# A change to a kernel

A Trainium2 kernel in Tile. Each change is traced through the code before it is run; then its result is given, and at the end why.

## The inputs

From the reference program:

~~~python
D_MODEL = 2048
BATCH = 1
SEQ = 256
DEPTH = 1
GRID_W = 64
EPS = 1e-6
ROPE_THETA = 10000.0
DA_HEADS = 4
DA_HEAD_DIM = 128
DA_WIDTH = DA_HEADS * 2 * DA_HEAD_DIM
Q_BLOCK = 128
NA_HEADS = 8
NA_HEAD_DIM = 128
NA_WIDTH = NA_HEADS * NA_HEAD_DIM
NA_KH_MAX = 8
NA_KW = 16
D_FF = 4 * D_MODEL
N_BRANCHES = 2
IN_SPLITS = [DA_WIDTH, DA_WIDTH, DA_WIDTH, NA_WIDTH, NA_WIDTH, NA_WIDTH, N_BRANCHES * D_MODEL]
IN_COLS = sum(IN_SPLITS)
kernel_name = "hybrid_diffattn_neighattn_gated_encoder"
_drawn_inputs = setup_inputs
def setup_inputs(seed: int = 0) -> dict:
    key = jax.random.key(seed)
    ks = jax.random.split(key, 20)
    f32 = jnp.float32
    def nrm(k, shape, scale):
        return jax.random.normal(k, shape, f32) * scale
    def gain(k, n):
        return 1.0 + 0.05 * jax.random.normal(k, (DEPTH, n), f32)
    return {
        "x": jax.random.normal(ks[0], (BATCH, SEQ, D_MODEL), f32),
        "w_in": nrm(ks[1], (DEPTH, D_MODEL, IN_COLS), D_MODEL ** -0.5),
        "w_branch_a": nrm(ks[2], (DEPTH, DA_WIDTH, D_MODEL), DA_WIDTH ** -0.5),
        "w_branch_b": nrm(ks[3], (DEPTH, NA_WIDTH, D_MODEL), NA_WIDTH ** -0.5),
        "w_out": nrm(ks[4], (DEPTH, D_MODEL, D_MODEL), D_MODEL ** -0.5),
        "norm_mix_pre": gain(ks[5], D_MODEL),
        "norm_mix_post": gain(ks[6], D_MODEL),
        "norm_mlp_pre": gain(ks[7], D_MODEL),
        "norm_mlp_post": gain(ks[8], D_MODEL),
        "lam_q1": nrm(ks[9], (DEPTH, DA_HEAD_DIM), 0.1),
        "lam_k1": nrm(ks[10], (DEPTH, DA_HEAD_DIM), 0.1),
        "lam_q2": nrm(ks[11], (DEPTH, DA_HEAD_DIM), 0.1),
        "lam_k2": nrm(ks[12], (DEPTH, DA_HEAD_DIM), 0.1),
        "subln_w": gain(ks[13], 2 * DA_HEAD_DIM),
        "na_rpb": nrm(ks[14], (DEPTH, NA_HEADS, 2 * NA_KH_MAX - 1, 2 * NA_KW - 1), 0.1),
        "w_up": nrm(ks[15], (DEPTH, D_MODEL, D_FF), D_MODEL ** -0.5),
        "w_down": nrm(ks[16], (DEPTH, D_FF, D_MODEL), D_FF ** -0.5),
    }
def setup_inputs(seed=0):
    import zlib
    import numpy as np
    out = dict(_drawn_inputs(seed))
    spreads = {}
    factors = {'na_rpb': 3.514}
    for name, (base, spread) in spreads.items():
        noise = np.random.default_rng([zlib.crc32(name.encode()), seed]).standard_normal(out[name].shape)
        drawn = base * np.exp(spread * noise) if base else spread * noise
        out[name] = __import__('jax').numpy.asarray(drawn.astype(out[name].dtype))
    for name, factor in factors.items():
        out[name] = (out[name] * factor).astype(out[name].dtype)
    return out
~~~

## The kernel

This version passes the check below. Parts that the changes do not touch are left out, as marked.

~~~python
from contextlib import ExitStack, nullcontext
from functools import partial
import numpy as np
import concourse.bass as bass
import concourse.tile as tile
from concourse import mybir
from concourse.masks import make_identity
from concourse._compat import with_exitstack
F32 = mybir.dt.float32
F32R = mybir.dt.float32r
AF = mybir.ActivationFunctionType
ALU = mybir.AluOpType
AX = mybir.AxisListType
P = 128
D = 2048
T = 256
KD = D // P
DFF = 4 * D
HD = 128
EPS = 1e-6
LAMBDA_INIT = 0.8 - 0.6 * float(np.exp(-0.3 * 0))
SCALE = HD**-0.5
GRID_W = 64
NA_KW = 16
NEG = -1e30
NMM = 4
QA, KA, VA, QN, KN, VN, GA, GB = 0, 1024, 2048, 3072, 4096, 5120, 6144, 8192
TC = dict(schedule_with_timeline_sim=True)
@with_exitstack
def encoder_layer(ctx: ExitStack, tc: tile.TileContext, a, out):
    nc = tc.nc
    PSUM = bass.MemoryType.PSUM
    const = ctx.enter_context(tc.tile_pool(name="const", bufs=1))
    pages = ctx.enter_context(tc.tile_pool(name="pages", bufs=27))
    wp = ctx.enter_context(tc.tile_pool(name="wp", bufs=3))
    tiny = ctx.enter_context(tc.tile_pool(name="tiny", bufs=8))
    dram = ctx.enter_context(tc.tile_pool(name="dram", bufs=1, space=bass.MemoryType.DRAM))
    temps = ctx.enter_context(ExitStack())
    tmp = temps.enter_context(tc.tile_pool(name="tmp", bufs=6))
    mm = ctx.enter_context(tc.tile_pool(name="mm", bufs=NMM, space=PSUM))
    ms = ctx.enter_context(tc.tile_pool(name="ms", bufs=8 - NMM, space=PSUM))
    def page(shape, dt, name):
        return pages.tile(shape, dt, tag="pg", name=name)
    def t1k(name):
        return tmp.tile([P, T], F32, tag="t1k", name=name)
    def t2k(name, dt=F32):
        return tmp.tile([P, 2, T], dt, tag="t2k", name=name, bufs=7)
    def bank(name, big=False):
        if big:
            return mm.tile([P, 512], F32, tag="mm", name=name)
        return ms.tile([P, 512], F32, tag="ms", name=name)
    def small(w, name):
        return tiny.tile([P, w], F32, tag=f"s{w}", name=name)
    def junk512(n):
        return tmp.tile([P, 2, T], F32, tag="t2k", name=n, bufs=7)
    def along_tokens(r, b, name):
        ps = bank(f"{name}_p")
        for t in range(2):
            dg = t1k(f"{name}_d{t}")
            nc.vector.tensor_scalar_mul(dg[:, :P], ident, r[:, t : t + 1])
            nc.tensor.matmul(ps[:, t * P : (t + 1) * P], ones, dg[:, :P], start=True, stop=True)
        nc.scalar.copy(b, ps[:, :T])
    def inv_rms(ss, n, name, r=None):
        w = ss.shape[1]
        ms_ = small(w, f"{name}_m")
        nc.vector.tensor_scalar(ms_, ss, 1.0 / n, EPS, op0=ALU.mult, op1=ALU.add)
        if r is None:
            r = small(w, f"{name}_r")
        nc.gpsimd.tensor_tensor(r, ms_, expo[:, :w], op=ALU.pow)
        return r
    last_load = [None]
    def load(src, k0, nk, c0, cw, name):
        raw = wp.tile([P, nk, cw], F32, tag="raw", name=f"{name}_w")
        view = src[k0 * P : (k0 + nk) * P, c0 : c0 + cw].rearrange("(k p) c -> p k c", p=P)
        last_load[0] = nc.sync.dma_start(raw, view).ins
        return raw
    def split(raw, name, pieces=2, after=()):
        _, nk, cw = raw.shape
        hi = wp.tile([P, nk, cw], F32R, tag="hi", name=f"{name}_h")
        lo = wp.tile([P, nk, cw], F32R, tag="lo", name=f"{name}_l")
# ... lines 81 to 91 left out
        return hi, lo
    def weight(src, k0, nk, c0, cw, name, after=()):
        return split(load(src, k0, nk, c0, cw, name), name, after=after)
    g_pre = const.tile([P, KD], F32, name="g_pre")
    nc.scalar.dma_start(g_pre, a["g_mix_pre"])
    ident = const.tile([P, P], F32, name="ident")
    make_identity(nc, ident)
    expo = const.tile([P, 4], F32, name="expo")
    nc.gpsimd.memset(expo, -0.5)
    ones = const.tile([P, P], F32, name="ones")
# ... lines 102 to 106 left out
    for i in range(4):
# ... lines 108 to 110 left out
        if i == 0:
            raw = wp.tile([P, 4, 512], F32, tag="raw", name="first0_w")
# ... lines 113 to 123 left out
    g_mlp = const.tile([P, KD], F32, name="g_mlp")
    subln = const.tile([P, 2], F32, name="subln")
    cosT = const.tile([P, T], F32, name="cosT")
    sinT = const.tile([P, T], F32, name="sinT")
    lq = t2k("lq").rearrange("p a (b d) -> p (a b) d", d=HD)
    mask = const.tile([P, GRID_W], F32, name="mask")
    def small_inputs():
        nc.sync.dma_start(cosT, a["cosT"])
        nc.sync.dma_start(sinT, a["sinT"])
        for i, n in enumerate(("lam_q1", "lam_k1", "lam_q2", "lam_k2")):
            nc.sync.dma_start(lq[:, i], a[n].partition_broadcast(P))
        nc.sync.dma_start(subln, a["subln"])
        nc.sync.dma_start(mask, a["mask"])
        nc.sync.dma_start(g_mlp, a["g_mlp_pre"])
# ... lines 138 to 140 left out
    def advance(n):
        if chores:
            with tc.issue_after(last_load[0]):
                chores.pop(0)()
        for _ in range(n):
            if pending:
                g = pending.pop(0)
                if next(g, None):
                    pending.append(g)
    def wgroup(src, c0, act, nk, evac, name, first=(), hook=None, mid=None, after={}, k_first=False, inner=None):
        ps = [bank(f"{name}_p{b}", True) for b in range(4)]
        def product(b, k, w):
            hi, lo = w
            cs = slice(b * P, (b + 1) * P)
            mv = act(k)
            nc.tensor.matmul(ps[b], hi[:, k % 4, cs], mv, start=(k == 0), stop=False)
            nc.tensor.matmul(
                ps[b][:, :T], lo[:, k % 4, cs], mv[:, :T], start=False, stop=(k == nk - 1)
            )
        for ch in range(nk // 4):
            ks = range(ch * 4, ch * 4 + 4)
            order = hook(ch) if hook else None
            advance(pace[0])
            if ch < len(first):
                w = split(first[ch], f"{name}_{ch}", 4 if ch == 0 else 2, order)
            else:
                w = weight(src, ch * 4, 4, c0, 512, f"{name}_{ch}", [after.get(ch, ())] * 2)
            if k_first and ch == 0:
                last = None
                for k in ks:
                    last = (inner(k) if inner else None) or last
                    with tc.issue_after(last) if last else nullcontext():
                        for b in range(4):
                            product(b, k, w)
            else:
                for b in range(4):
                    for k in ks:
                        product(b, k, w)
                    if ch == nk // 4 - 1:
                        if mid and b == 0:
                            mid()
                        evac(b, ps[b])
    def agroup(src, c0, stat, nk, evac, name, tail=1, between=None):
        ps = [bank(f"{name}_p{t}", True) for t in range(2)]
        def product(t, k, w):
            hi, lo = w
            sh, sl = stat(k, t)
            nc.tensor.matmul(ps[t], sh, hi[:, k % 4], start=(k == 0), stop=False)
            nc.tensor.matmul(ps[t], sh, lo[:, k % 4], start=False, stop=False)
            nc.tensor.matmul(ps[t], sl, hi[:, k % 4], start=False, stop=(k == nk - 1))
        n = nk // 4
        for ch in range(n - tail):
            advance(pace[0])
            w = weight(src, ch * 4, 4, c0, 512, f"{name}_{ch}")
            for t in range(2):
                for k in range(ch * 4, ch * 4 + 4):
                    product(t, k, w)
        advance(pace[0])
        ws = [weight(src, ch * 4, 4, c0, 512, f"{name}_{ch}") for ch in range(n - tail, n)]
        for t in range(2):
            last = None
            for i, k in enumerate(range((n - tail) * 4, nk)):
                if t and between:
                    last = between(i) or last
                with tc.issue_after(last) if last else nullcontext():
                    product(t, k, ws[i // 4])
            evac(t, ps[t])
    def halves(ps, name):
        r = t1k(f"{name}_r")
        nc.scalar.copy(r, ps[:, T:])
        s = t1k(f"{name}_s")
        nc.vector.tensor_add(s, ps[:, :T], r)
        return s
# ... lines 214 to 234 left out
    rx = const.tile([P, 2], F32, name="rx")
    rxb = const.tile([P, T], F32, name="rxb")
    rxs = const.tile([P, 2], F32, name="rxs")
    lam = const.tile([P, 1], F32, name="lam")
    subs = const.tile([P, 2], F32, name="subs")
    bias = []
    NR = 7
    W = 2 * GRID_W - 1
    skew = dram.tile([8 * NR, GRID_W, W], F32, name="skew")
    ssx = const.tile([P, 8], F32, name="ssx")
    def row_scales():
        sx = small(2, "sx")
        nc.vector.tensor_reduce(sx, ssx.rearrange("p (t h) -> p t h", h=4), axis=AX.X, op=ALU.add)
        inv_rms(sx, D, "rx", rx)
        along_tokens(rx, rxb, "rxb")
        nc.vector.tensor_scalar_mul(rxs, rx, SCALE)
        nc.vector.tensor_mul(cosT, cosT, rxb)
        nc.vector.tensor_mul(sinT, sinT, rxb)
    def head_constants():
        lv = t2k("lv")
        lpv = lv[:, 0].rearrange("p (c d) -> p c d", c=2)
        nc.vector.tensor_mul(lpv, lq[:, 0::2], lq[:, 1::2])
        ls = small(2, "ls")
        nc.vector.tensor_reduce(ls, lpv, axis=AX.X, op=ALU.add)
        le = small(2, "le")
        nc.scalar.activation(le, ls, AF.Exp)
        nc.vector.scalar_tensor_tensor(
            lam, le[:, 0:1], LAMBDA_INIT, le[:, 1:2], op0=ALU.add, op1=ALU.subtract
        )
        nc.vector.tensor_scalar_mul(subs, subln, 1.0 - LAMBDA_INIT)
    def skew_write(h):
        nc.sync.dma_start(
            skew[h * NR : (h + 1) * NR].rearrange("r c j -> c r j"),
            a["rpbp"][h].partition_broadcast(GRID_W),
        )
# ... lines 270 to 282 left out
    def x_squares(i):
        for t in range(2):
            j = junk512("jx0").rearrange("p a b -> p (a b)")
            nc.scalar.activation(
                j, xp[i][:, t], AF.Square, accum_out=ssx[:, t * 4 + i : t * 4 + i + 1]
            )
    def postlude():
        with tc.issue_after(last_load[0]):
            small_inputs()
        row_scales()
        head_constants()
    def prelude(ch):
        acts = x_parts(0) if ch == 0 else None
        if ch < 3:
            x_parts(ch + 1)
        if ch >= 2:
            x_squares(ch - 2)
        if ch == 3:
            x_squares(2)
            x_squares(3)
        return [[]] + [acts[i : i + 1] for i in range(3)] if ch == 0 else None
    oT = {}
    def parts(dst, at, src):
        hi, lo = dst
        nc.scalar.copy(hi[at], src)
        nc.vector.tensor_sub(lo[at], src, hi[at].bitcast(F32))
    def product3(ps, stat, s_at, mov, m_at, start, stop):
        for i, (sp, mp) in enumerate(((0, 0), (0, 1), (1, 0))):
            nc.tensor.matmul(
                ps, stat[sp][s_at], mov[mp][m_at], start=start and i == 0, stop=stop and i == 2
            )
    def rope_evac(dst):
        def evac(b, ps):
            s = halves(ps, "rope")
            u = t1k("rope_u")
            nc.vector.tensor_mul(u[0:64], s[64:128], sinT[64:128])
            nc.vector.tensor_mul(u[64:128], s[0:64], sinT[0:64])
            nc.vector.tensor_mul(s, s, cosT)
            nc.vector.tensor_add(s, s, u)
            parts(dst, (slice(None), b), s)
        return evac
    def plain_evac(dst):
        def evac(b, ps):
            parts(dst, (slice(None), b), halves(ps, "pl"))
        return evac
    def scaled_evac(dst):
        def evac(b, ps):
            s = halves(ps, "sc")
            nc.vector.tensor_mul(s, s, rxb)
            parts(dst, (slice(None), b), s)
        return evac
    def v_evac(dst):
        hi, lo = dst
        def evac(t, ps):
            r = rx[:, t : t + 1]
            nc.scalar.activation(hi[:, t], ps, AF.Copy, scale=r)
            nc.vector.scalar_tensor_tensor(
                lo[:, t], ps, r, hi[:, t].bitcast(F32), op0=ALU.mult, op1=ALU.subtract
            )
        return evac
    def p_transposed(p, name):
        pt = bank(f"{name}_pt")
        for kt in range(2):
            for t in range(2):
                nc.tensor.transpose(
                    pt[:, kt * T + t * P : kt * T + (t + 1) * P],
                    p[:, t, kt * P : (kt + 1) * P],
                    ident,
                )
        r = [t2k(f"{name}_pT{i}", F32R) for i in range(2)]
        parts(r, slice(None), pt.rearrange("p (k q) -> p k q", k=2))
        return r
    def diff_head(h, qT, kT, v, hl):
        p = t2k(f"dp{h}")
        for t in range(2):
            s = bank(f"ds{h}{t}")
            for c in range(2):
                product3(
# ... lines 361 to 364 left out
                    (slice(None), hl * 2 + c),
                    True,
                    True,
                )
            nb = small(2, f"dnb{h}{t}")
            nc.vector.tensor_reduce(
                nb, s.rearrange("p (c k) -> p c k", c=2), axis=AX.X, op=ALU.max, negate=True
            )
            nbs = small(2, f"dnbs{h}{t}")
            nc.vector.tensor_scalar_mul(nbs, nb, SCALE)
            e = t2k(f"de{h}{t}")
            z = small(2, f"dz{h}{t}")
            for c in range(2):
                nc.scalar.activation(
# ... lines 379 to 381 left out
                    bias=nbs[:, c : c + 1],
                    scale=SCALE,
                    accum_out=z[:, c : c + 1],
                )
# ... lines 386 to 389 left out
            nc.vector.scalar_tensor_tensor(
                p[:, t], e[:, 0], rz[:, 0:1], e[:, 1], op0=ALU.mult, op1=ALU.subtract
            )
        yield True
        pT = p_transposed(p, f"d{h}")
        yield True
        o = bank(f"do{h}")
        for t in range(2):
            for kt in range(2):
# ... lines 399 to 407 left out
        ss = small(2, f"dss{h}")
        on = t2k(f"don{h}")
        for t in range(2):
            nc.scalar.activation(
                on[:, t], o[:, t * T : (t + 1) * T], AF.Square, accum_out=ss[:, t : t + 1]
            )
        r = inv_rms(ss, 2 * HD, f"dr{h}")
        for t in range(2):
            nc.vector.tensor_scalar_mul(on[:, t], o[:, t * T : (t + 1) * T], r[:, t : t + 1])
        yield True
        pt = bank(f"dot{h}")
        for eb in range(2):
            for t in range(2):
                nc.tensor.transpose(
                    pt[:, eb * T + t * P : eb * T + (t + 1) * P],
                    on[:, t, eb * P : (eb + 1) * P],
                    ident,
                )
        ot = page([P, 2, 512], F32R, f"oaT{h}")
        for eb in range(2):
            src = pt[:, eb * T : (eb + 1) * T]
            g = subs[:, eb : eb + 1]
            nc.scalar.activation(ot[:, eb, :T], src, AF.Copy, scale=g)
            nc.vector.scalar_tensor_tensor(
                ot[:, eb, T:], src, g, ot[:, eb, :T].bitcast(F32), op0=ALU.mult, op1=ALU.subtract
            )
            oT["a", h * 2 + eb] = ot[:, eb]
    def na_head(h, qT, kT, v, hl):
        p = t2k(f"np{h}")
        s = bank(f"ns{h}")
        for t in range(2):
            product3(
# ... lines 440 to 443 left out
                (slice(None), hl),
                True,
                True,
            )
        b = bias[h // 2][:, h % 2]
        for t in range(2):
            nc.vector.scalar_tensor_tensor(
# ... lines 451 to 453 left out
                b[:, 2 - 2 * t : 6 - 2 * t].rearrange("p i c -> p (i c)"),
                op0=ALU.mult,
                op1=ALU.add,
            )
        nb = small(2, f"nnb{h}")
        nc.vector.tensor_reduce(nb, p, axis=AX.X, op=ALU.max, negate=True)
        z = small(2, f"nz{h}")
        for t in range(2):
# ... lines 462 to 466 left out
        for t in range(2):
            nc.vector.tensor_scalar_mul(p[:, t], p[:, t], rz[:, t : t + 1])
        yield True
        pT = p_transposed(p, f"n{h}")
        yield True
        o = bank(f"no{h}")
        for kt in range(2):
            product3(
# ... lines 475 to 482 left out
        if h % 2 == 0:
            oT["nt", h // 2] = page([P, 2, 512], F32R, f"onT{h}")
        ot = oT["nt", h // 2][:, h % 2]
        nc.scalar.copy(ot[:, :T], o[:, :T])
        nc.vector.tensor_sub(ot[:, T:], o[:, :T], ot[:, :T].bitcast(F32))
        oT["n", h] = ot
    w_in = a["w_in"]
    head = dict(first=first, hook=prelude, mid=postlude, k_first=True)
    for kind in ("a", "n"):
        for half in range(2):
            qc, kc, vc = (QA, KA, VA) if kind == "a" else (QN, KN, VN)
            off = half * 512
            nm = f"{kind}{half}"
            qT, kT = [[page([P, 4, T], F32R, f"{c}{nm}{i}") for i in range(2)] for c in "qk"]
            v = [page([P, 2, 512], F32R, f"v{nm}{i}") for i in range(2)]
            qev, kev = (rope_evac, rope_evac) if kind == "a" else (plain_evac, scaled_evac)
            wgroup(w_in, qc + off, hmov, KD, qev(qT), f"q{nm}", **(head if nm == "a0" else {}))
            wgroup(w_in, kc + off, hmov, KD, kev(kT), f"k{nm}")
            agroup(w_in, vc + off, hstat, KD, v_evac(v), f"v{nm}")
            if kind == "a":
                pending += [diff_head(half * 2 + hl, qT, kT, v, hl) for hl in range(2)]
            else:
                pending += [na_head(half * 4 + hl, qT, kT, v, hl) for hl in range(4)]
            if nm == "a0":
                chores += [partial(skew_write, h) for h in range(8)]
            elif nm == "a1":
                chores += [partial(position_bias, j) for j in range(2)]
            elif nm == "n0":
                chores += [lambda: None] * 10 + [partial(position_bias, j) for j in range(2, 4)]
    pace[0] = 2
    def wtile(tag, name):
        return wp.tile([P, 4, 512], F32R, tag=tag, name=name)
    def pair_weights(view, name, seven, low=None):
        raw = wp.tile([P, 4, 512], F32, tag="raw", name=f"{name}r")
        last_load[0] = nc.sync.dma_start(raw.rearrange("p (h b) c -> p h (b c)", h=2), view).ins
        h1, l1 = wtile("hi", f"{name}h"), wtile("lo", f"{name}l")
        if not seven:
            nc.scalar.copy(h1, raw)
            nc.vector.tensor_sub(l1, raw, h1.bitcast(F32))
            return h1, l1
        t = [page([P, 2, 512], F32, f"{name}t{i}") for i in range(2)]
        nc.scalar.copy(h1[:, 1:4], raw[:, 1:4])
        nc.vector.tensor_add(t[0], raw[:, 1:3], raw[:, 0:1].to_broadcast([P, 2, 512]))
        nc.vector.tensor_add(t[1][:, 0], t[0][:, 0], raw[:, 2])
        nc.vector.tensor_add(t[1][:, 1], t[1][:, 0], raw[:, 3])
        nc.vector.tensor_sub(l1[:, 1:4], raw[:, 1:4], h1[:, 1:4].bitcast(F32))
        h2, l2 = [], []
        for i in range(2):
            for part, n in ((h2, "eh"), (l2, "el")):
                shape, n = [P, 2, 512], f"{name}{n}{i}"
                if low and part is l2:
                    part.append(low(shape, F32R, n))
                else:
                    part.append(mid.tile(shape, F32R, tag="e", name=n))
            nc.scalar.copy(h2[i], t[i])
            nc.vector.tensor_sub(l2[i], t[i], h2[i].bitcast(F32))
        return h1, l1, h2, l2
    PLAIN = ((1, 0, 1), (2, 0, 0), (3, 1, 1), (7, 1, 0))
    class Products:
        def __init__(self, name, mm_banks, used=range(8)):
            self.ps = {i: bank(f"{name}{i}", i in mm_banks) for i in used}
            self.begun = set()
            self.in_order, self.after = False, None
        def add(self, i, stat, w, blk, last=False):
            (sh, sl), (wh, wl) = stat, w
            for n, (st, mv) in enumerate(((sh, wh), (sh, wl), (sl, wh))):
                with tc.issue_after(self.after) if self.after else nullcontext():
                    ins = nc.tensor.matmul(
                        self.ps[i], st, mv[:, blk], start=i not in self.begun, stop=last and n == 2
                    ).ins
                self.begun.add(i)
                self.after = ins if self.in_order else None
        def seven(self, stat, w, last):
            r, t = w[:2], list(zip(*w[2:]))
            self.add(0, stat(0), r, 1, last)
            self.add(2, stat(6), r, 2)
            self.add(1, stat(1), r, 3)
            self.add(4, stat(3), t[0], 0, last)
            self.add(6, stat(4), t[0], 1, last)
            self.add(5, stat(5), t[1], 0, last)
            self.add(3, stat(2), t[1], 1)
        def eight(self, stat, w, which, last):
            i, t, half = PLAIN[which]
            for k in range(2):
                self.add(i, stat(k, t), w, k * 2 + half, last and k == 1)
        def combine(self, z):
            c11, c12, c21, c22 = z[0][:, 1], z[0][:, 0], z[1][:, 1], z[1][:, 0]
            nc.scalar.copy(c11, self.ps[0])
            nc.vector.tensor_add(c12, c11, self.ps[5])
            nc.vector.tensor_add(c21, c12, self.ps[6])
            nc.vector.tensor_sub(c12, self.ps[4], c12)
            nc.vector.tensor_sub(c22, self.ps[4], c21)
    def wide_group(name, kinds, view, stat7, stat8, mm_banks, z, piece, each=None):
        any7 = any(s for _, s in kinds)
        pr = Products(name, mm_banks, range(8) if any7 else (1, 2, 3, 7))
        for n, (i, seven) in enumerate(kinds):
            if each:
                each(n)
            w = pair_weights(view(i), f"{name}_{i}", seven)
            if seven:
                final = not any(s for _, s in kinds[n + 1 :])
                pr.seven(partial(stat7, i), w, final)
                if final:
                    pr.combine(z)
                continue
            end = n == len(kinds) - 1
            for which in range(4):
                pr.eight(partial(stat8, i), w, which, end)
                if end:
                    b, t, half = PLAIN[which]
                    piece(t, half, pr.ps[b], any7)
    def sums_of(p1, p2, name, hi=None, lo=None):
        a11, a21, a12, a22 = p1[:, :P], p1[:, P:], p2[:, :P], p2[:, P:]
        s = t2k(f"{name}s").rearrange("p a (b c) -> p (a b) c", b=2)
        nc.vector.tensor_sub(s[:, 0], a21, a22)
        nc.vector.tensor_sub(s[:, 1], a11, a21)
        nc.vector.tensor_sub(s[:, 2], s[:, 0], a11)
        nc.vector.tensor_add(s[:, 3], a12, s[:, 2])
        parts_ = page([P, 2, 4, P], F32R, name)
        nc.scalar.copy(parts_[:, 0], s)
        nc.vector.tensor_sub(parts_[:, 1], s, parts_[:, 0].bitcast(F32))
        return parts_
    hsum = {}
    mid = None
    def h_sums(i):
        f = t2k(f"hf{i}")
        for k in range(2):
            d = hT[i][:, k].bitcast(F32)
            nc.vector.tensor_add(f[:, k], d[:, :T], d[:, T:])
        hsum[i] = sums_of(f[:, 0], f[:, 1], f"hs{i}")
    def hstat7(i, n):
        if n < 3:
            return hstat(i * 2 + (n > 0), n // 2)
        return hsum[i][:, 0, n - 3], hsum[i][:, 1, n - 3]
    hstat8 = lambda i, k, t: hstat(i * 2 + k, t)
    def ostat8(o, i, k, t):
        d = oT[o, i * 2 + k]
        return d[:, t * P : (t + 1) * P], d[:, T + t * P : T + (t + 1) * P]
    MIXED = [(1, 0), (0, 1), (2, 0), (3, 1), (4, 0), (6, 1), (5, 0), (7, 0)]
    ALL8 = [(i, 0) for i in range(8)]
    mT = []
    mixed = []
    def mixed_T(h, n):
        mh, ml = page([P, 4, T], F32R, f"mh{h}{n}"), page([P, 4, T], F32R, f"ml{h}{n}")
        for b in range(2):
            pt = bank(f"mT{h}{n}{b}")
            for j in range(2):
                for t in range(2):
                    c = (n * 4 + b * 2 + j) * P
                    nc.tensor.transpose(
                        pt[:, j * T + t * P : j * T + (t + 1) * P],
                        mixed[h][t].rearrange("p a b -> p (a b)")[:, c : c + P],
                        ident,
                    )
            at = slice(b * 2, b * 2 + 2)
            src = pt.rearrange("p (j q) -> p j q", j=2)
            nc.scalar.copy(mh[:, at], src)
            nc.vector.tensor_sub(ml[:, at], src, mh[:, at].bitcast(F32))
        mT.append((mh, ml))
    for h in range(2):
        gate = []
        for br, gc in (("a", GA), ("b", GB)):
            z = [page([P, 2, 512], F32, f"g{br}{h}{t}") for t in range(2)]
            def gate_piece(t, half, ps, summed, z=z):
                zt = z[t][:, half]
                if summed:
                    nc.vector.tensor_add(zt, zt, ps)
                nc.scalar.activation(
                    zt, zt if summed else ps, AF.Sigmoid, scale=rx[:, t : t + 1]
                )
            first_one = h == 0 and br == "a"
            def each(n):
                advance(2)
                if n >= 4 and n < 7:
                    h_sums((0, 3, 6)[n - 4])
            wide_group(
                f"g{br}{h}",
                ALL8 if first_one else MIXED,
                lambda i, c=gc + h * 1024: w_in[i * T : (i + 1) * T, c : c + 1024].rearrange(
                    "(k p) c -> p k c", p=P
                ),
                hstat7,
                hstat8,
                (1, 2, 3, 7),
                z,
                gate_piece,
                each=each if first_one else None,
            )
            if first_one:
                advance(99)
                temps.close()
                stage = ctx.enter_context(ExitStack())
                mid = stage.enter_context(tc.tile_pool(name="mid", bufs=5, reuse_waits="tile"))
            gate.append(z)
        for br, src, o, z in (("a", a["w_branch_a"], "a", gate[0]), ("b", a["w_branch_b"], "n", gate[1])):
            def br_piece(t, half, ps, summed, z=z, br=br, gate=gate):
                zt = z[t][:, half]
                nc.vector.tensor_mul(zt, zt, ps)
                if br == "b":
                    nc.vector.tensor_add(gate[0][t][:, half], gate[0][t][:, half], zt)
            wide_group(
                f"b{br}{h}",
                ALL8[:4],
                lambda i, src=src, c=h * 1024: src[i * T : (i + 1) * T, c : c + 1024].rearrange(
                    "(k p) c -> p k c", p=P
                ),
                None,
                partial(ostat8, o),
                (1, 2, 3, 7),
                None,
                br_piece,
                each=(lambda n: mixed_T(0, n // 2) if n in (0, 2) else None) if h and br == "a" else None,
            )
        mixed.append(gate[0])
    for n in range(2):
        mixed_T(1, n)
    stage.close()
    temps = ctx.enter_context(ExitStack())
    tmp = temps.enter_context(tc.tile_pool(name="tmp", bufs=6, reuse_waits="tile"))
    def mstat(k, t):
        mh, ml = mT[k // 4]
        return mh[:, k % 4, t * P : (t + 1) * P], ml[:, k % 4, t * P : (t + 1) * P]
    gpost = [page([P, 1024], F32, f"gpost{h}") for h in range(2)]
    for h in range(2):
        nc.sync.dma_start(
            gpost[h], a["g_mix_post"][:, h * 1024 : (h + 1) * 1024].partition_broadcast(P)
        )
    x2 = [page([P, 1024], F32, f"x2_{i}") for i in range(4)]
    for t in range(2):
        for h in range(2):
            nc.sync.dma_start(
                x2[t * 2 + h], x[t * P : (t + 1) * P, h * 1024 : (h + 1) * 1024]
            )
    yw = [page([P, 1024], F32, f"yw{i}") for i in range(4)]
    ssy = [small(4, f"ssy{t}") for t in range(2)]
    ss2 = [small(4, f"ss2{t}") for t in range(2)]
    ry = const.tile([P, 2], F32, name="ry")
    r2 = const.tile([P, 2], F32, name="r2")
    r2b = const.tile([P, T], F32, name="r2b")
    hT2 = [page([P, 2, 512], F32R, f"h2T{i}") for i in range(8)]
    def post_norm(t):
        sy = small(1, f"sy{t}")
        nc.vector.tensor_reduce(sy, ssy[t], axis=AX.X, op=ALU.add)
        inv_rms(sy, D, f"ry{t}", ry[:, t : t + 1])
    def residual_parts(t, c, after=None):
        cs = slice((c % 2) * 512, (c % 2 + 1) * 512)
        xt = x2[t * 2 + c // 2][:, cs]
        with tc.issue_after(after) if after else nullcontext():
            nc.vector.scalar_tensor_tensor(
                xt, yw[t * 2 + c // 2][:, cs], ry[:, t : t + 1], xt, op0=ALU.mult, op1=ALU.add
            )
        for h in range(2):
            pt = bank(f"h2T_t{t}{c}{h}")
            for i in range(2):
                kk = h * 2 + i
                last = nc.tensor.transpose(
                    pt[:, i * P : (i + 1) * P], xt[:, kk * P : (kk + 1) * P], ident
                )
            for i in range(2):
                k = c * 4 + h * 2 + i
                d = hT2[k // 2][:, k % 2]
                src = pt[:, i * P : (i + 1) * P]
                hi = d[:, t * P : (t + 1) * P]
                g = g_mlp[:, k : k + 1]
                act = nc.scalar.activation(hi, src, AF.Copy, scale=g)
                vec = nc.vector.scalar_tensor_tensor(
                    d[:, T + t * P : T + (t + 1) * P],
                    src,
                    g,
                    hi.bitcast(F32),
                    op0=ALU.mult,
                    op1=ALU.subtract,
                )
        return last.ins, act.ins, vec.ins
    def between(i):
        return residual_parts(0, i - 5)[0] if i in (5, 6) else None
    def mlp_squares(t):
        for c in range(4):
            cs = slice((c % 2) * 512, (c % 2 + 1) * 512)
            j = junk512("jx").rearrange("p a b -> p (a b)")
            nc.scalar.activation(
                j, x2[t * 2 + c // 2][:, cs], AF.Square, accum_out=ss2[t][:, c : c + 1]
            )
    def mlp_scale(t):
        s2 = small(1, f"s2{t}")
        nc.vector.tensor_reduce(s2, ss2[t], axis=AX.X, op=ALU.add)
        inv_rms(s2, D, f"r2{t}", r2[:, t : t + 1])
    for cg in range(4):
        def y_evac(t, ps, cg=cg):
            j = junk512("jy").rearrange("p a b -> p (a b)")
            nc.scalar.activation(j, ps, AF.Square, accum_out=ssy[t][:, cg : cg + 1])
            cs = slice((cg % 2) * 512, (cg % 2 + 1) * 512)
            nc.vector.tensor_mul(yw[t * 2 + cg // 2][:, cs], ps, gpost[cg // 2][:, cs])
            if cg == 3:
                post_norm(t)
        agroup(
            a["w_out"], cg * 512, mstat, KD, y_evac, f"y{cg}", *((2, between) if cg == 3 else ())
        )
    tail = [residual_parts(1, 0)]
    after = {1: tail[0][1:]}
    def first_up_inner(k):
        if k == 1:
            tail.append(residual_parts(1, 1, tail[0][2]))
            after[2] = tail[-1][1:]
            return tail[-1][0]
    def first_up_chunk(ch):
        if 1 <= ch <= 2:
            residual_parts(0, ch + 1)
            tail.append(residual_parts(1, ch + 1, tail[-1][2]))
        if ch == 2:
            with tc.issue_after(tail[-1][1]):
                for t in range(2):
                    mlp_squares(t)
            for t in range(2):
                mlp_scale(t)
    first_up = dict(
        after=after,
        hook=first_up_chunk,
        inner=first_up_inner,
        mid=partial(along_tokens, r2, r2b, "r2b"),
        k_first=True,
    )
    NG = DFF // 512
    FIRST = (NG - 4, NG - 2)
    kept = {}
    def seven_of(cg):
        return cg % 2 == 0
    def act_sets(cg, u):
        srcs = []
        if seven_of(cg):
            a11, a21 = u[:, 0:2, :P], u[:, 0:2, P:]
            a12, a22 = u[:, 2:4, :P], u[:, 2:4, P:]
            sums = page([P, 4, 2, P], F32, f"sm{cg}")
            nc.vector.tensor_sub(sums[:, 0], a21, a22)
            nc.vector.tensor_sub(sums[:, 1], a11, a21)
            nc.vector.tensor_sub(sums[:, 2], sums[:, 0], a11)
            nc.vector.tensor_add(sums[:, 3], a12, sums[:, 2])
            own = [(slice(0, 1), a11.unsqueeze(1)),
                   (slice(1, 3), u[:, 2:4].rearrange("p k (t q) -> p t k q", t=2))]
            if cg in FIRST:
                own.append((slice(3, 4), a21.unsqueeze(1)))
            srcs = [([P, 1 + len(own), 2, P], own), ([P, 4, 2, P], [(slice(0, 4), sums)])]
        else:
            srcs = [([P, 4, T], [(slice(0, 4), u)])]
        got = []
        for i, (shape, pieces) in enumerate(srcs):
            hi, lo = page(shape, F32R, f"ah{cg}{i}"), page(shape, F32R, f"al{cg}{i}")
            for at, src in pieces:
                nc.scalar.copy(hi[:, at], src)
                nc.vector.tensor_sub(lo[:, at], src, hi[:, at].bitcast(F32))
            for n, part in (("h", hi), ("l", lo)):
                kd = dram.tile(shape, F32, name=f"keep{n}{cg}{i}", tag=f"keep{n}{cg}{i}")
                nc.gpsimd.dma_start(kd, part.bitcast(F32))
                kept[cg, i, n] = (shape, kd)
            got.append([hi, lo])
        return got
    def act_again(cg, g):
        out = []
        for i in range(2 if seven_of(cg) else 1):
            got = []
            for n in "hl":
                shape, kd = kept[cg, i, n]
                t = page(shape, F32R, f"b{n}{g}{cg}{i}")
                nc.scalar.dma_start(t.bitcast(F32), kd)
                got.append(t)
            out.append(got)
        return out
    sets = {}
    for cg in range(NG):
        u = page([P, 4, T], F32, f"u{cg}")
        def u_evac(b, ps, u=u):
            s = halves(ps, "up")
            nc.vector.scalar_tensor_tensor(s, s, 0.0, r2b, op0=ALU.max, op1=ALU.mult)
            nc.scalar.activation(u[:, b], s, AF.Square)
        wgroup(a["w_up"], cg * 512, lambda k: hT2[k // 2][:, k % 2], KD, u_evac, f"u{cg}", **({} if cg else first_up))
        got = act_sets(cg, u)
        if NG - 4 <= cg < NG - 2:
            sets[0, cg] = got
    temps.close()
    mid = ctx.enter_context(tc.tile_pool(name="mid2", bufs=5, reuse_waits="tile"))
    wd = a["w_down"].rearrange("(g h j p) c -> p h g j c", h=2, j=2, p=P)
    def dstat7(sets, j, n):
        part, at = (0, n) if n < 3 else (1, n - 3)
        return tuple(p[:, at, j] for p in sets[part])
    def dstat8(sets, cg, j, k, t):
        if seven_of(cg):
            return tuple(p[:, ((0, 3), (1, 2))[k][t], j] for p in sets[0])
        return tuple(p[:, j + 2 * k, t * P : (t + 1) * P] for p in sets[0])
    zw = {}
    ssd = [small(4, f"ssd{t}") for t in range(2)]
    def gain(g, t, half):
        z = zw[g, t][:, half]
        nc.vector.tensor_mul(z, z, gp2[g][:, half * 512 : (half + 1) * 512])
    def down_piece(g, t, half, ps):
        z = zw[g, t][:, half]
        nc.vector.tensor_add(z, z, ps)
        sq = page([P, 512], F32, f"jd{g}{t}{half}")
        c = g * 2 + half
        nc.scalar.activation(sq, z, AF.Square, accum_out=ssd[t][:, c : c + 1])
        if g:
            gain(g, t, half)
    def finish(t):
        sd = small(1, f"sd{t}")
        nc.vector.tensor_reduce(sd, ssd[t], axis=AX.X, op=ALU.add)
        rd = inv_rms(sd, D, f"rd{t}")
        for c in range(4):
            cs = slice((c % 2) * 512, (c % 2 + 1) * 512)
            z = zw[c // 2, t][:, c % 2]
            nc.vector.scalar_tensor_tensor(
                z, z, rd, x2[t * 2 + c // 2][:, cs], op0=ALU.mult, op1=ALU.add
            )
            nc.sync.dma_start(out[t * P : (t + 1) * P, c * 512 : (c + 1) * 512], z)
    blocks = [[NG - 4] + list(range(0, NG - 4, 2)) + [NG - 2], [NG - 2] + list(range(0, NG - 2, 2))]
    for g in range(2):
        pr = Products(f"p{g}", (1, 2, 3, 7))
        for bi, b in enumerate(blocks[g]):
            end = bi == len(blocks[g]) - 1
            if bi == 0:
                steps = [(b + 1, 0, 0), (b, 1, 0), (b, 0, 1), (b + 1, 1, 0)]
            elif end:
                steps = [(b + 1, 0, 0), (b, 0, 1), (b, 1, 0), (b + 1, 1, 0)]
                pr.in_order = True
            else:
                steps = [(b, 0, 1), (b + 1, 0, 0), (b, 1, 1), (b + 1, 1, 0)]
            for n, (cg, j, seven) in enumerate(steps):
                w = pair_weights(wd[:, :, cg, j, g * 1024 : (g + 1) * 1024], f"d{g}{cg}{j}", seven, page)
                if n == 0:
                    for c in range(2):
                        if not end:
                            sets[g, blocks[g][bi + 1] + c] = act_again(blocks[g][bi + 1] + c, g)
                        elif not g:
                            sets[1, b + c] = sets[0, b + c]
                if g == 1 and bi == 5 and n == 0:
                    gp2 = [page([P, 1024], F32, f"gp2{h}") for h in range(2)]
                    for h in range(2):
                        nc.sync.dma_start(
                            gp2[h],
                            a["g_mlp_post"][:, h * 1024 : (h + 1) * 1024].partition_broadcast(P),
                        )
                if g == 1 and bi == 6:
                    gain(0, n // 2, n % 2)
                if seven:
                    pr.seven(partial(dstat7, sets[g, cg], j), w, end)
                    if end:
                        for t in range(2):
                            zw[g, t] = page([P, 2, 512], F32, f"zw{g}{t}")
                        pr.combine([zw[g, t] for t in range(2)])
                    continue
                last = end and n == 3
                for which in range(4):
                    pr.eight(partial(dstat8, sets[g, cg], cg, j), w, which, last)
                    if last:
                        bank_, t, half = PLAIN[which]
                        down_piece(g, t, half, pr.ps[bank_])
                        if g and which % 2:
                            finish(which // 2)
def _host_arrays(inputs):
    f = {k: np.ascontiguousarray(v) for k, v in inputs.items()}
    arr = {
# ... lines 942 to 945 left out
        "w_out": f["w_out"][0],
        "w_up": f["w_up"][0],
        "w_down": f["w_down"][0],
        "g_mix_pre": f["norm_mix_pre"][0].reshape(KD, P).T,
        "g_mlp_pre": f["norm_mlp_pre"][0].reshape(KD, P).T,
        "g_mix_post": f["norm_mix_post"],
        "g_mlp_post": f["norm_mlp_post"],
# ... lines 953 to 971 left out
def kernel(**inputs):
    import concourse.bacc as _bacc
    from concourse.bass_utils import run_bass_kernel_spmd as _run
    arrays = {f"in_{k}": v for k, v in _host_arrays(inputs).items()}
    nc = _bacc.Bacc("TRN2", target_bir_lowering=False, num_devices=1)
    aps = {
        k[3:]: nc.dram_tensor(k, v.shape, mybir.dt.from_np(v.dtype), kind="ExternalInput").ap()
        for k, v in arrays.items()
    }
    o = nc.dram_tensor("out_y", (T, D), F32, kind="ExternalOutput").ap()
    with tile.TileContext(nc, **TC) as tc:
        encoder_layer(tc, aps, o)
    r = _run(nc, [arrays], core_ids=[0])
    return r.results[0]["out_y"].reshape(1, T, D)
~~~

## The check

Each version is built for the chip and then run in the instruction-level simulator with its race detector on. The run must end, and the outputs must be finite and agree with the reference within bounds. A version can fail by a data race, a semaphore race, a deadlock, NaN or inf, wrong values, a read of memory that it has not written, or a refusal by the build. The simulator fills memory that was never written with NaN and refuses most reads of bytes that still belong to an earlier tile. Tile gives a tile its slot at its first write; tiles of one tag take their slots in the order in which the code first writes them, while other ready work may be reordered; a deadlock over slots is found when the kernel is built.

## Change 1, to the kernel above

~~~diff
--- before.py
+++ after.py
@@ -539,12 +539,15 @@
         return h1, l1, h2, l2
     PLAIN = ((1, 0, 1), (2, 0, 0), (3, 1, 1), (7, 1, 0))
     class Products:
-        def __init__(self, name, mm_banks, used=range(8)):
-            self.ps = {i: bank(f"{name}{i}", i in mm_banks) for i in used}
+        def __init__(self, name, mm_banks):
+            self.name, self.mm_banks = name, mm_banks
+            self.ps = {}
             self.begun = set()
             self.in_order, self.after = False, None
         def add(self, i, stat, w, blk, last=False):
             (sh, sl), (wh, wl) = stat, w
+            if i not in self.ps:
+                self.ps[i] = bank(f"{self.name}{i}", i in self.mm_banks)
             for n, (st, mv) in enumerate(((sh, wh), (sh, wl), (sl, wh))):
                 with tc.issue_after(self.after) if self.after else nullcontext():
                     ins = nc.tensor.matmul(
@@ -572,9 +575,9 @@
             nc.vector.tensor_add(c21, c12, self.ps[6])
             nc.vector.tensor_sub(c12, self.ps[4], c12)
             nc.vector.tensor_sub(c22, self.ps[4], c21)
-    def wide_group(name, kinds, view, stat7, stat8, mm_banks, z, piece, each=None):
+    def wide_group(name, kinds, view, stat7, stat8, mm_banks, z, piece, each=None, turn=None):
         any7 = any(s for _, s in kinds)
-        pr = Products(name, mm_banks, range(8) if any7 else (1, 2, 3, 7))
+        pr = Products(name, mm_banks)
         for n, (i, seven) in enumerate(kinds):
             if each:
                 each(n)
@@ -586,14 +589,23 @@
                     pr.combine(z)
                 continue
             end = n == len(kinds) - 1
+            if turn and n < 2:
+                ahead = [*ahead, (i, w)] if n else [(i, w)]
+                for t in range(2) if n else ():
+                    for ii, ww in ahead:
+                        for which in (2 * t, 2 * t + 1):
+                            pr.eight(partial(stat8, ii), ww, which, False)
+                    if not t:
+                        turn()
+                continue
             for which in range(4):
                 pr.eight(partial(stat8, i), w, which, end)
                 if end:
                     b, t, half = PLAIN[which]
                     piece(t, half, pr.ps[b], any7)
-    def sums_of(p1, p2, name, hi=None, lo=None):
+    def sums_of(p1, p2, name):
         a11, a21, a12, a22 = p1[:, :P], p1[:, P:], p2[:, :P], p2[:, P:]
-        s = t2k(f"{name}s").rearrange("p a (b c) -> p (a b) c", b=2)
+        s = page([P, 4, P], F32, f"{name}s")
         nc.vector.tensor_sub(s[:, 0], a21, a22)
         nc.vector.tensor_sub(s[:, 1], a11, a21)
         nc.vector.tensor_sub(s[:, 2], s[:, 0], a11)
@@ -671,8 +683,7 @@
             if first_one:
                 advance(99)
                 temps.close()
-                stage = ctx.enter_context(ExitStack())
-                mid = stage.enter_context(tc.tile_pool(name="mid", bufs=5, reuse_waits="tile"))
+                mid = ctx.enter_context(tc.tile_pool(name="mid", bufs=5, reuse_waits="tile"))
             gate.append(z)
         for br, src, o, z in (("a", a["w_branch_a"], "a", gate[0]), ("b", a["w_branch_b"], "n", gate[1])):
             def br_piece(t, half, ps, summed, z=z, br=br, gate=gate):
@@ -696,9 +707,6 @@
         mixed.append(gate[0])
     for n in range(2):
         mixed_T(1, n)
-    stage.close()
-    temps = ctx.enter_context(ExitStack())
-    tmp = temps.enter_context(tc.tile_pool(name="tmp", bufs=6, reuse_waits="tile"))
     def mstat(k, t):
         mh, ml = mT[k // 4]
         return mh[:, k % 4, t * P : (t + 1) * P], ml[:, k % 4, t * P : (t + 1) * P]
@@ -718,7 +726,6 @@
     ss2 = [small(4, f"ss2{t}") for t in range(2)]
     ry = const.tile([P, 2], F32, name="ry")
     r2 = const.tile([P, 2], F32, name="r2")
-    r2b = const.tile([P, T], F32, name="r2b")
     hT2 = [page([P, 2, 512], F32R, f"h2T{i}") for i in range(8)]
     def post_norm(t):
         sy = small(1, f"sy{t}")
@@ -759,7 +766,7 @@
     def mlp_squares(t):
         for c in range(4):
             cs = slice((c % 2) * 512, (c % 2 + 1) * 512)
-            j = junk512("jx").rearrange("p a b -> p (a b)")
+            j = page([P, 512], F32, f"jx{t}{c}")
             nc.scalar.activation(
                 j, x2[t * 2 + c // 2][:, cs], AF.Square, accum_out=ss2[t][:, c : c + 1]
             )
@@ -769,7 +776,7 @@
         inv_rms(s2, D, f"r2{t}", r2[:, t : t + 1])
     for cg in range(4):
         def y_evac(t, ps, cg=cg):
-            j = junk512("jy").rearrange("p a b -> p (a b)")
+            j = page([P, 512], F32, f"jy{t}{cg}")
             nc.scalar.activation(j, ps, AF.Square, accum_out=ssy[t][:, cg : cg + 1])
             cs = slice((cg % 2) * 512, (cg % 2 + 1) * 512)
             nc.vector.tensor_mul(yw[t * 2 + cg // 2][:, cs], ps, gpost[cg // 2][:, cs])
@@ -778,30 +785,18 @@
         agroup(
             a["w_out"], cg * 512, mstat, KD, y_evac, f"y{cg}", *((2, between) if cg == 3 else ())
         )
-    tail = [residual_parts(1, 0)]
-    after = {1: tail[0][1:]}
-    def first_up_inner(k):
-        if k == 1:
-            tail.append(residual_parts(1, 1, tail[0][2]))
-            after[2] = tail[-1][1:]
-            return tail[-1][0]
-    def first_up_chunk(ch):
-        if 1 <= ch <= 2:
-            residual_parts(0, ch + 1)
-            tail.append(residual_parts(1, ch + 1, tail[-1][2]))
-        if ch == 2:
-            with tc.issue_after(tail[-1][1]):
-                for t in range(2):
-                    mlp_squares(t)
+    def first_up(n):
+        if n == 2:
             for t in range(2):
+                residual_parts(t, 2 - (1 - t))
+            residual_parts(1, 2)
+        if n == 4:
+            for t in range(2):
+                residual_parts(t, 3)
+        if n == 5:
+            for t in range(2):
+                mlp_squares(t)
                 mlp_scale(t)
-    first_up = dict(
-        after=after,
-        hook=first_up_chunk,
-        inner=first_up_inner,
-        mid=partial(along_tokens, r2, r2b, "r2b"),
-        k_first=True,
-    )
     NG = DFF // 512
     FIRST = (NG - 4, NG - 2)
     kept = {}
@@ -848,18 +843,66 @@
             out.append(got)
         return out
     sets = {}
-    for cg in range(NG):
+    h2sum = {}
+    def h2stat8(i, k, t):
+        d = hT2[i][:, k]
+        return d[:, t * P : (t + 1) * P], d[:, T + t * P : T + (t + 1) * P]
+    def h2stat7(i, n):
+        if n < 3:
+            return h2stat8(i, int(n > 0), n // 2)
+        return h2sum[i][:, 0, n - 3], h2sum[i][:, 1, n - 3]
+    def u_sets(cg, z):
         u = page([P, 4, T], F32, f"u{cg}")
-        def u_evac(b, ps, u=u):
-            s = halves(ps, "up")
-            nc.vector.scalar_tensor_tensor(s, s, 0.0, r2b, op0=ALU.max, op1=ALU.mult)
-            nc.scalar.activation(u[:, b], s, AF.Square)
-        wgroup(a["w_up"], cg * 512, lambda k: hT2[k // 2][:, k % 2], KD, u_evac, f"u{cg}", **({} if cg else first_up))
+        for b in range(2):
+            pt = bank(f"uT{cg}{b}")
+            for j in range(2):
+                for t in range(2):
+                    c = (b * 2 + j) * P
+                    nc.tensor.transpose(
+                        pt[:, j * T + t * P : j * T + (t + 1) * P], z[t][:, cg % 2, c : c + P], ident
+                    )
+            nc.scalar.activation(
+                u[:, b * 2 : b * 2 + 2], pt.rearrange("p (j q) -> p j q", j=2), AF.Square
+            )
         got = act_sets(cg, u)
         if NG - 4 <= cg < NG - 2:
             sets[0, cg] = got
-    temps.close()
-    mid = ctx.enter_context(tc.tile_pool(name="mid2", bufs=5, reuse_waits="tile"))
+    def u_piece(t, half, ps, summed, z):
+        zt = z[t][:, half]
+        if summed:
+            nc.vector.tensor_add(zt, zt, ps)
+        nc.scalar.activation(zt, zt if summed else ps, AF.Relu, scale=r2[:, t : t + 1])
+    UPS = [(0, 0), (1, 0), (2, 0), (3, 1), (4, 0), (5, 1), (6, 0), (7, 0)]
+    uz = None
+    for g in range(DFF // 1024):
+        z = [page([P, 2, 512], F32, f"u{g}{t}") for t in range(2)]
+        def up_each(n, g=g, uz=uz):
+            if not g:
+                first_up(n)
+                if n == 7:
+                    for i in (3, 5):
+                        f = page([P, 2, T], F32, f"h2f{i}")
+                        for k in range(2):
+                            d = hT2[i][:, k].bitcast(F32)
+                            nc.vector.tensor_add(f[:, k], d[:, :T], d[:, T:])
+                        h2sum[i] = sums_of(f[:, 0], f[:, 1], f"h2s{i}")
+            elif n in (1, 2):
+                u_sets(g * 2 - 3 + n, uz)
+        wide_group(
+            f"u{g}",
+            UPS if g else ALL8,
+            lambda i, c=g * 1024: a["w_up"][i * T : (i + 1) * T, c : c + 1024].rearrange(
+                "(k p) c -> p k c", p=P
+            ),
+            h2stat7,
+            h2stat8,
+            (1, 2, 3, 7),
+            z,
+            partial(u_piece, z=z),
+            each=up_each,
+            turn=None if g else partial(residual_parts, 1, 0),
+        )
+        uz = z
     wd = a["w_down"].rearrange("(g h j p) c -> p h g j c", h=2, j=2, p=P)
     def dstat7(sets, j, n):
         part, at = (0, n) if n < 3 else (1, n - 3)
@@ -906,6 +949,8 @@
                 steps = [(b, 0, 1), (b + 1, 0, 0), (b, 1, 1), (b + 1, 1, 0)]
             for n, (cg, j, seven) in enumerate(steps):
                 w = pair_weights(wd[:, :, cg, j, g * 1024 : (g + 1) * 1024], f"d{g}{cg}{j}", seven, page)
+                if g == 0 and bi == 0 and n in (1, 2):
+                    u_sets(NG - 3 + n, uz)
                 if n == 0:
                     for c in range(2):
                         if not end:
~~~

### Trace

1. Diff, in order:
   - `Products.__init__`/`add`: PSUM banks are obtained at first `add` (tags mm, ms), no longer up front.
   - `wide_group`: new `turn`; with it the first two blocks run t=0 for both, then `turn()`, then t=1.
   - `sums_of`: scratch moves from tag t2k to a page, `[P,4,P]` F32.
   - `mid` stays open; the second `tmp`, `stage`, `mid2` and `r2b` go.
   - `mlp_squares`, `y_evac`: junk moves to pages `[P,512]`.
   - `first_up_inner`/`first_up_chunk` become `first_up(n)`, which calls `residual_parts` on x2 and hT2.
   - `w_up`: `wgroup` becomes `wide_group` over 8 groups of 1024 columns, with `u_sets`, `u_piece`, `h2stat7`, `h2stat8`.
   - Down loop: `u_sets` for 14 and 15 at n=1, 2.

2. Lazy banks. Could a bank request cross with a live group? mm holds 4 slots and ms holds 4. In a plain group only 1, 2, 3, 7 are asked for, all in mm. In `UPS` the trips n=0..2 open 1, 2, 7, 3 in mm, and n=3 opens 0, 4, 6, 5 in ms, since `seven` adds 0, 2, 1, 4, 6, 5, 3. The `uT` banks of `u_sets` are requested at n=1 and n=2, before those four ms banks, and are evacuated by `nc.scalar.activation(u[:, b * 2 : b * 2 + 2], ...)`. `combine` runs at n=5 and reads 0, 5, 6, 4, all opened by then. The order is consistent.

3. Accumulation flags. `start=i not in self.begun` still gives one first matmul per bank per group, also when `turn` reorders: at n=1, t=0 the first matmul into bank 1 starts it, and later blocks add. The Trainium skill's PSUM page says a first matmul clears the bits of the whole bank in the quadrants written; each output has its own bank, so no other sum is cut. For `w` in the ahead list, two `hi`/`lo` sets are live against `bufs=3`. This place closes.

4. `sums_of` and junk pages. `[P,4,P]` F32 is 2 KiB inside a page slot that already holds `[P,2,512]`, 4 KiB. Writers come before the readers: four vector ops fill `s[:, 0..3]`, then `parts_` is copied. Later uses of `t2k`, `t1k` or `junk512` after `temps.close()`: none remain in the tail. `h_sums` runs with `first_one`, before the close. Space: tmp's second life was 6×1 + 7×2 = 20 KiB, and `mid` with five `[P,2,512]` is 20 KiB, so that exchange is even.

5. Page pressure in the up phase. Held at g=7: x2 4, hT2 8, h2s 2, z and uz 4, which is 18. For cg=12 `u_sets` adds u 1, sums 1, hi/lo 4, giving 24; cg=13 then has 18 + 4 kept + u 1 + 2 = 25. The pool has `bufs=27`. No stall is seen here. In the down loop, u_sets(14) at n=1 meets x2 4, uz 2, sets 6, act_again 6 and its own 6, which is 24.

6. Operands of the new ops. The Relu on z takes a `[P,1]` scale from r2; squared after the transpose this gives relu²(r2·y), as the old `r2b` route did, since r2 is positive. `r2` is written by `mlp_scale` at n=5, and `u_piece` first reads it at n=7. `pt` in PSUM is read by ScalarE, which is legal.

7. Now the order of `residual_parts(t, c)`. It writes hT2 for k = 4c..4c+3, so pages 2c and 2c+1, columns `t * P` of the high half and `T + t * P` of the low half. It also updates `xt` in place with `xt = yw * ry + xt`. All eight pairs (t, c) must run exactly once. The calls:
   - `between(i)` with `i in (5, 6)`, in the t=1 pass of y3: (0,0), (0,1).
   - `turn=partial(residual_parts, 1, 0)` in the middle of n=1: (1,0).
   - `first_up(2)`: `residual_parts(t, 2 - (1 - t))`. For t=0, 2−(1−0)=1, so (0,1). For t=1, 2−0=2, so (1,2). Then `residual_parts(1, 2)`: (1,2).
   - `first_up(4)`: (0,3), (1,3).

8. Comparing with the required set: (0,1) runs twice, (1,2) runs twice, and (1,1) and (0,2) run nowhere. Is some other caller left? The removed `tail = [residual_parts(1, 0)]`, `first_up_inner` with its (1,1), and `first_up_chunk` with its (0,2) are gone, and `first_up`, `between` and `turn` are all that remain.

9. The first reader. In group u0, n=0 and n=1 use `h2stat8(0, ...)` and `h2stat8(1, ...)`: pages 0 and 1, t=0 written by (0,0) and t=1 by (1,0). Those close. At n=2, i=2, `pr.eight` reads for t=0 `hT2[2][:, k]` columns 0..127 and 512/2=256..383 (T=256), written by (0,1). For which=2 and 3, t=1, it reads columns 128..255 and 384..511. Only (1,1) would write them, and it never runs. The tile has its slot, taken at the first write by (0,1), so the build has a place to point to.

10. What lies in those bytes? The hT2 pages come from the 27-slot `pg` tag, which has passed through q, k, v, oT and gate pages before; a slot's earlier tile still owns the half not rewritten, or else nothing ever wrote it. In both cases the PE's stationary load reads bytes that hT2[2] never received. Does anything fill them later? At n=7 the sums for i=3 and i=5 only read. So no schedule supplies them.

11. Further consequences. At n=4 and n=5, hT2[4] and hT2[5] at t=0 (c=2) are read with the same defect. x2 for (0,1) and (1,2) receives the yw term twice, which would give wrong values, and x2 for (1,1) and (0,2) misses it. These come after, or are hidden behind, the read in step 9.

12. Down loop. `u_sets(14)` at n=1 and `u_sets(15)` at n=2 of block 0 use `uz`, the last z. `kept` for 14 and 15 is written there, before `act_again(14, 0)`, which the next-to-last block issues. No fault here. The bodies of `split`, `x_parts` and the heads are partly left out, and nothing above depends on them.

13. Weighing: the certain fault is the t=1 half of hT2[2], read by the u0 matmuls at n=2 with no writer on any schedule. It is met before any output comparison of the doubled residual, and the slot and bank counts give no reason for the build to stop. The forecast is a simulator refusal of a read of unwritten or foreign bytes; NaN is the lesser alternative if such bytes pass through.

Verdict before the run: it reads memory that it has not written, or goes out of bounds (chance of passing: 2 in 100).

### Result

The version read memory that it had not written, or went out of bounds.

~~~text
RuntimeError: Attempt to read data for sbuf tensor h2T2_4849 (id: 666) accessed memory that's potentially conflicting with
  - jy00_4973 (line 43, id: 684)
~~~

## Trying a fix

Steps 8 to 10 found this fault. The refused read is of `h2T2`, that is `hT2[2]`, whose missing writer is pair (1,1). The message supplies the earlier owner: `jy00`, the junk page of `y_evac` for t=0, cg=0. The repair must supply (1,1) and (0,2) in place of the repeats.

~~~diff
--- before.py
+++ after.py
@@ -789,5 +789,5 @@
         if n == 2:
             for t in range(2):
-                residual_parts(t, 2 - (1 - t))
+                residual_parts(1 - t, 1 + t)
             residual_parts(1, 2)
         if n == 4:
~~~

The loop at n=2 now gives (1,1) and (0,2), and the next line gives (1,2). With `between`, `turn` and n=4, each of the eight pairs runs once, before the products that read its columns. The call count is unchanged, as are the page and bank requests per call. About 23 of 27 pages are live around the y groups. The remaining risk is a fault in the later up or down phases, which this early refusal hid. Chance of passing: 90 in 100.

The patched version passed the check.

The pass bears out that the missing (1,1) caused the reported refusal. The same line also supplies (0,2), without which `hT2[4]` and `hT2[5]` would have been read unwritten at t=0. The pages, banks and space sufficed in the build; the patched version was not run on a chip. The patch cures the fault: it changes only the pairs named, adds no extra order and gives up no part of the change. The printed code shows no other place to mend.

## Why change 1 failed

The check's own rule decides: most reads of bytes that still belong to an earlier tile are refused, the read by this matmul among them, and a tile's slot, taken at its first write, does not fill its other columns. Before the change, `first_up_inner` ran (1,1) at k=1 and `first_up_chunk` ran (0,2) and (1,2), each ahead of the chunk that read them. By the code a chip is harmed too: no write supplies those columns, so stale bytes would enter the sum (not run).

The trace in hindsight. Steps 7 to 9 decided it, and they hold: the call list, the missing (1,1) and (0,2), and the reader at n=2 for t=1. Step 2 misorders the mm banks: by `PLAIN` they open as 1, 2, 3, 7, all at n=0. Step 5 counts z beside uz, though z takes its slot at its first write, in `combine` at n=5, and it leaves out the two `t` pages of `pair_weights` in the seven blocks and, in the down loop, its two `low` pages. Neither slip touches the cause.

Step 10 left the earlier owner open, between older pages and none; the message settles it as a page that this change added. The second fault, in step 11, is real by the code: the `yw` term is added twice for (0,1) and (1,2), and is missing for (1,1) and (0,2). The failing run stopped before any output was compared, so it does not show this. The patched version lacks it, since each pair runs once there, and its outputs agreed with the reference.

To carry over. When calls that each fill part of a tile and update another in place are rescheduled, list every (t, c) pair over all remaining callers, and check that each occurs exactly once and before the first block that reads its columns.
